# A change to a kernel

A Trainium2 kernel in raw Bass. Each change is traced through the code before it is run; then its result is given, and at the end why.

## The inputs

From the reference program:

~~~python
D_MODEL = 1024
BATCH = 1
SEQ = 512
DEPTH = 1
CHUNK = 64
D_MIX = D_MODEL
GM_GROUPS = 8
GM_GROUP_DIM = 64
GM_WIDTH = GM_GROUPS * GM_GROUP_DIM
GM_BLOCK = 128
DN_HEADS = 4
DN_HEAD_DIM = 128
DN_WIDTH = DN_HEADS * DN_HEAD_DIM
DN_CONV = 4
D_IN = 2 * GM_WIDTH + 4 * DN_WIDTH + 2 * DN_HEADS
D_FF = 2816
EPS = 1e-6
N_META = 16
BLOCK = 128
PAD = BLOCK - N_META
HEAD_DIM = 64
SB_HEADS = 8
SB_WIDTH = SB_HEADS * HEAD_DIM
SWA_Q_HEADS = 16
SWA_KV_HEADS = 2
SWA_GROUP = SWA_Q_HEADS // SWA_KV_HEADS
SWA_WIDTH = SWA_Q_HEADS * HEAD_DIM
SWA_KV_WIDTH = SWA_KV_HEADS * HEAD_DIM
WINDOW = 128
ROPE_THETA = 10000.0
RMS_EPS = 1e-6
SPLITS = (SB_WIDTH, SB_WIDTH, SB_WIDTH, SWA_WIDTH, SWA_KV_WIDTH, SWA_KV_WIDTH, SB_WIDTH, SWA_WIDTH, D_MODEL, D_MODEL)
IN_COLS = sum(SPLITS)
_drawn_inputs = setup_inputs
def setup_inputs(seed=0):
    out = dict(first_inputs(seed))
    for name, value in second_inputs(seed + 1).items():
        if name != "x":
            out[name + "_2"] = value
    return out
def setup_inputs(seed=0):
    import zlib
    import numpy as np
    out = dict(_drawn_inputs(seed))
    spreads = {}
    factors = {'gm_ln_g': 3.445,
     'gm_ln_b': 8.0,
     'dn_norm': 3.304,
     'ffn2_norm': 3.352,
     'norm_gain_2': 8.0,
     'attn_sinks_2': 8.0,
     'final_norm_gain_2': 2.702}
    for name, (base, spread) in spreads.items():
        noise = np.random.default_rng([zlib.crc32(name.encode()), seed]).standard_normal(out[name].shape)
        drawn = base * np.exp(spread * noise) if base else spread * noise
        out[name] = __import__('jax').numpy.asarray(drawn.astype(out[name].dtype))
    for name, factor in factors.items():
        out[name] = (out[name] * factor).astype(out[name].dtype)
    return out
~~~

## The kernel

This version passes the check below. Parts that the changes do not touch are left out, as marked.

~~~python
from contextlib import ExitStack
import numpy as np
import concourse.bass as bass
from concourse import mybir
P = 128
F32 = mybir.dt.float32
F32R = mybir.dt.float32r
ALU = mybir.AluOpType
ACT = mybir.ActivationFunctionType
AX_X = mybir.AxisListType.X
T = 512
D = 1024
KD = D // P
TT = T // P
FF = 2816
FP = FF // (2 * P)
SLAB = 2048
SC = SLAB // KD
META = 16
TM = META + T
CH = 64
NC = T // CH
H = 4
LEVELS = 6
GG = 8
HD = 64
# ... lines 27 to 31 left out
N_MIX = N_FFN1 + 3 * FP
# ... lines 33 to 39 left out
N_SLABS = N_OUT2 + 4
def constants():
    i, j = np.arange(P)[:, None], np.arange(P)[None, :]
    same = i // CH == j // CH
# ... lines 44 to 52 left out
    half = HD // 2
# ... lines 54 to 70 left out
def program(nc, a, out):
    with ExitStack() as ctx:
        sem = lambda name: ctx.enter_context(nc.semaphore(name))
        cursor = [(nc.sbuf_base + 31) // 32 * 32]
        def sb(name, shape, dt=F32):
            t = nc.alloc_sbuf_tensor_at(name, shape, dt, offset=cursor[0])
            cursor[0] += (4 * int(np.prod(shape[1:])) + 31) // 32 * 32
            return t
# ... lines 79 to 93 left out
        rtok = sb("rtok", [P, TT])
        sq = sb("sq", [P, 2, T])
        smalls_at = cursor[0]
        sumsq = sb("sumsq", [P, TM])
        gs = sb("gs", [P, 2, T])
        hf = sb("hf", [P, 2, T])
# ... lines 100 to 113 left out
        cumT, same, half0, half1 = (mixm[:, n] for n in range(4))
# ... lines 115 to 120 left out
        ya = sb("ya", [P, 4, T])
# ... lines 122 to 128 left out
        vb = sb("vb", [P, H, T])
# ... lines 130 to 143 left out
        vtok = sb("vtok", [P, TT, T])
# ... lines 145 to 163 left out
        yh = lambda k: ya_hi[:, k] if k < 4 else yb_hi[:, k - 4]
# ... lines 165 to 167 left out
        s_e, s_beta, s_a, s_t, s_g, s_ea = (sm[:, n] for n in range(6))
# ... lines 169 to 175 left out
        Qs = sb("Qs", [P, 4, T])
        Ks = sb("Ks", [P, 4, TM])
        Vs = sb("Vs", [P, TT, T])
# ... lines 179 to 183 left out
        Vw = sb("Vw", [P, TT, P])
        Vwm = sb("Vwm", [META, P])
        attm = sb("attm", [P, 1408])
        scan_mask, neg_diag, win_mask, meta_mask = attm[:, 0:512], attm[:, 512:640], attm[:, 640:896], attm[:, 896:1408]
# ... lines 188 to 192 left out
        cosT, sinT = ropec[:, 5 * P:5 * P + TM], ropec[:, 5 * P + TM:]
        kraw = sb("kraw", [P, TM])
        cursor[0] = work_at
# ... lines 196 to 201 stand in the diff
        cursor[0] = region
        g_lowt = sb("g_lowt", [P, 12, T])
# ... lines 204 to 209 left out
        assert cursor[0] <= nc.sbuf_usable_end
# ... lines 211 to 213 left out
        ost = sb("ost", [P, TT, D])
        gain_row = sb("gain_row", [P, D])
        gt = lambda t: g_lowt[:, t] if t < 12 else g_hight[:, t - 12]
        banks = [ctx.enter_context(nc.psum_tensor(f"bank{i}", [P, 512], F32)) for i in range(8)]
# ... lines 218 to 223 left out
        x_loaded = [sem(f"x_loaded{t}") for t in range(TT)]
        consts, hvec_in, rows_in, row0_in = sem("consts"), sem("hvec_in"), sem("rows_in"), sem("row0_in")
        slab_loaded = [sem("slab_loaded0"), sem("slab_loaded1")]
        hi_done, split_done = sem("hi_done"), sem("split_done")
        eighths = sem("eighths")
        xT_mm, x_ready, cols_ready = sem("xT_mm"), sem("x_ready"), sem("cols_ready")
        sq_done, acc_done, stat_mm, ln_done, rstd_done = (
            sem(s) for s in ("sq_done", "acc_done", "stat_mm", "ln_done", "rstd_done"))
        xhi_done, xlo_done, gain_done = sem("xhi_done"), sem("xlo_done"), sem("gain_done")
        rt_mm, rt_done, r4_st, r4_ln, f_done = sem("rt_mm"), sem("rt_done"), sem("r4_st"), sem("r4_ln"), sem("f_done")
        meta_act, meta_dve, meta_mm, meta_loaded = sem("meta_act"), sem("meta_dve"), sem("meta_mm"), sem("meta_loaded")
        out_done = sem("out_done")
        f_gate, f_up, f_silu, f_mul, f_hi, f_lo = (sem(s) for s in ("f_gate", "f_up", "f_silu", "f_mul", "f_hi", "f_lo"))
        mix_in, lnc_in = sem("mix_in"), sem("lnc_in")
        rw_done, conv_step, conv_done, qkv_done = sem("rw_done"), sem("conv_step"), sem("conv_done"), sem("qkv_done")
        ba_split, ba_mm, act_sm, dve_sm, cum_mm = sem("ba_split"), sem("ba_mm"), sem("act_sm"), sem("dve_sm"), sem("cum_mm")
        ws_mm, ws_done = sem("ws_mm"), sem("ws_done")
        l2sq, l2mm, l2rn, l2n, va_done = sem("l2sq"), sem("l2mm"), sem("l2rn"), sem("l2n"), sem("va_done")
        r_mm, kq_mm, kt_mm, vt_mm = sem("r_mm"), sem("kq_mm"), sem("kt_mm"), sem("vt_mm")
        rs_done, er_done, exp_done = sem("rs_done"), sem("er_done"), sem("exp_done")
        arg_done, at_done, qd_done, l_done, tok_done, vb_done = (
            sem(s) for s in ("arg_done", "at_done", "qd_done", "l_done", "tok_done", "vb_done"))
        ln_st, ln_act, ln_app = sem("ln_st"), sem("ln_act"), sem("ln_app")
        m_done, t_init, z_mm0, pp_mm, pp_copy, zt_mm, z_sub, t_sub = (
            sem(s) for s in ("m_done", "t_init", "z_mm0", "pp_mm", "pp_copy", "zt_mm", "z_sub", "t_sub"))
        nw_mm, nw_done, sgu_mm, ya_done = sem("nw_mm"), sem("nw_done"), sem("sgu_mm"), sem("ya_done")
        fz_ev = sem("fz_ev")
        vn_mm, vn_done, su_mm, s_done, o_mm, f_ev, ya_mul = (
            sem(s) for s in ("vn_mm", "vn_done", "su_mm", "s_done", "o_mm", "f_ev", "ya_mul"))
        ob_done, ob_sq, ob_mm, ob_rn, ob_nrm, yb_done, y_hi, y_lo = (
            sem(s) for s in ("ob_done", "ob_sq", "ob_mm", "ob_rn", "ob_nrm", "yb_done", "y_hi", "y_lo"))
        att_in, kr_mm, kr_st, kr_done, rot_mm, rp_st, rope_done = (
            sem(s) for s in ("att_in", "kr_mm", "kr_st", "kr_done", "rot_mm", "rp_st", "rope_done"))
        zm_mm, am_st, gm_st, z_mm, a_st, d_st, g_done, w_done, x_mm, e_done, pv_mm = (
            sem(s) for s in ("zm_mm", "am_st", "gm_st", "z_mm", "a_st", "d_st", "g_done", "w_done", "x_mm", "e_done", "pv_mm"))
        tm_done, wm_done, xm_mm, em_done, pvm_mm, o1_done, f2_ev = (
            sem(s) for s in ("tm_done", "wm_done", "xm_mm", "em_done", "pvm_mm", "o1_done", "f2_ev"))
        zsilu, bz_done = sem("zsilu"), sem("bz_done")
        z2_mm, s_st, s2_done, p2_done, n_st, pn_done, x2_mm, e2_done, pv2_mm, o2_done = (
# ... lines 263 to 269 stand in the diff
            return banks[(4 if s < 2 else 0) + t][:, SC * (s % 2):SC * (s % 2) + SC]
        def gain(q, d):
# ... lines 272 to 277 left out
        vwf = gs[:].rearrange("p a b -> p (a b)")[:, 0:TM]
        w3 = lambda u: (gs[:, 0], gs[:, 1], hf[:, 0])[u % 3]
        block = ctx.enter_context(nc.Block())
        @block.sync
        def _(sp):
# ... lines 283 to 287 left out
            def ffn(n0, wg, wu, wd):
# ... lines 289 to 291 left out
                if n0:
                    load(n0, g[:, :, 0:SC])
                load(n0 + 1, u[:, :, 0:SC])
                with sp.Fori(1, FP) as i:
                    load(n0 + 2 * i, g[:, :, bass.ds(i * SC, SC)], n0 % 2)
                    load(n0 + 2 * i + 1, u[:, :, bass.ds(i * SC, SC)], (n0 + 1) % 2)
# ... lines 298 to 343 left out
            for t in range(TT):
                sp.wait_ge(ost_v, 2 * t + 2)
                sp.dma_start(ov[t], ost[:, t]).then_inc(out_done, 16)
            sp.wait_ge(out_done, 16 * TT)
        @block.gpsimd
        def _(pool):
            parts = pool.alloc_register("high_parts")
            def split(n, slot, loads):
                pool.wait_ge(slab_loaded[slot], 16 * loads)
                if not isinstance(n, int) or n >= 2:
                    pool.wait_ge(eighths, 8 * (n - 1))
                done = n + 1
                if not isinstance(n, int):
                    pool.reg_add(parts, parts, 1)
                    done = parts
                nc.gpsimd.tensor_scalar(w_hi[:, slot], raw[:, slot], 1.0, 0.0, ALU.mult, ALU.add).then_inc(hi_done, 1)
                pool.wait_ge(hi_done, done)
                nc.gpsimd.tensor_tensor(w_lo[:, slot], raw[:, slot], w_hi[:, slot].bitcast(F32), ALU.subtract).then_inc(split_done, 1)
            pool.wait_ge(split_done, 1)
            split(1, 1, 1)
            def slabs(n0, n1):
                pool.reg_mov(parts, n0)
                with pool.Fori(n0 // 2, n1 // 2) as i:
                    split(2 * i, 0, i + 1)
                    split(2 * i + 1, 1, i + 1)
            last_before = N_MIX + 9
            assert N_SLABS % 2 and last_before % 2 == 0
            slabs(2, last_before)
            split(last_before, 0, last_before // 2 + 1)
            for h in range(H):
                e = (sq, hf)[h % 2]
                pool.wait_ge(rs_done, h + 1)
                if h >= 2:
                    pool.wait_ge(at_done, h - 1)
                    pool.wait_ge(l_done, h - 1)
                nc.gpsimd.tensor_tensor(quarters(e[:, 0]), quarters(gs[:, 0]), over4(neg_incl), ALU.add).then_inc(arg_done, 1)
                nc.gpsimd.tensor_tensor(quarters(e[:, 1]), over4(neg_strict), quarters(gs[:, 0]), ALU.subtract).then_inc(arg_done, 1)
            pool.wait_ge(ln_act, 2)
            pool.wait_ge(ln_st, 8)
            pool.wait_ge(lnc_in, 32)
            for t in range(TT):
                nc.gpsimd.tensor_scalar(vtok[:, t], vtok[:, t], mv[:, t, 0:1], rln[:, t:t + 1], ALU.subtract, ALU.mult).then_inc(ln_app, 1)
            for step, op in ((0, ALU.mult), (1, ALU.add)):
                for t in range(TT):
                    pool.wait_ge(ln_app, 4 * step + t + 1)
                    nc.gpsimd.tensor_tensor(vtok[:, t], vtok[:, t], lnc[:, step], op).then_inc(ln_app, 1)
            split(last_before + 1, 1, last_before // 2 + 1)
            slabs(last_before + 2, N_SLABS - 1)
            split(N_SLABS - 1, 0, N_SLABS // 2 + 1)
        @block.scalar
        def _(act):
            A = nc.scalar.activation
            def high(q, d):
                act.wait_ge(x_ready, 8 * q + d + 1)
                nc.scalar.mul(xn_hi[:, d, META:TM], xT[:, d], gain(q, d)).then_inc(xhi_done, 1)
            def square(q, d):
                if 8 * q + d >= 2:
                    act.wait_ge(acc_done, 8 * q + d - 1)
                A(sq[:, d % 2], xT[:, d], ACT.Square).then_inc(sq_done, 1)
            def root(q):
                act.preload_act_table_set("natural_log_exp_and_others")
                act.wait_ge(stat_mm, q + 1)
                A(rstd[:], banks[4][:], ACT.Ln, bias=epsc, scale=1.0 / D).then_inc(ln_done, 1)
                act.wait_ge(ln_done, q + 1)
                A(rstd[:], rstd[:], ACT.Exp, scale=-0.5).then_inc(rstd_done, 1)
# ... lines 409 to 413 left out
            def ffn(base):
                def pair(i, guard):
                    for f in range(2):
                        act.wait_ge(f_gate, base + 2 * i + f + 1)
                        A(gs[:, f], gs[:, f], ACT.Silu).then_inc(f_silu, 1)
                    for f in range(2):
                        act.wait_ge(f_mul, base + 2 * i + f + 1)
                        dst = h_hi[:, bass.ds(2 * i + f, 1), :] if guard else h_hi[:, f:f + 1, :]
                        nc.scalar.copy(dst.rearrange("p a t -> p (a t)"), hf[:, f]).then_inc(f_hi, 1)
                pair(0, False)
# ... lines 424 to 457 left out
            for j in range(12):
                if j == 8:
# ... lines 460 to 463 left out
                    A(hp(s_e), ba[:, 0:4], ACT.Exp, scale=-1.0).then_inc(act_sm, 1)
                    act.wait_ge(dve_sm, 2)
                    A(s_t, s_a, ACT.Abs).then_inc(act_sm, 1)
                    act.wait_ge(act_sm, 2)
                    A(s_t, s_t, ACT.Exp, scale=-1.0).then_inc(act_sm, 1)
                    act.wait_ge(act_sm, 3)
                    A(s_t, s_t, ACT.Ln, bias=1.0).then_inc(act_sm, 1)
                    A(s_ea[:, 0:4], hvec[:, 1], ACT.Exp).then_inc(act_sm, 1)
                    act.wait_ge(dve_sm, 7)
                    A(s_eg, s_c[:, 0], ACT.Exp).then_inc(act_sm, 1)
                    act.wait_ge(dve_sm, 9)
                    A(s_kd, s_kd, ACT.Exp).then_inc(act_sm, 1)
                    A(egl[:], s_c[:, 2:4], ACT.Exp).then_inc(act_sm, 1)
                    def l2_root(i):
# ... lines 478 to 480 left out
                        A(gs[:, i % 2], banks[4 + i % 2][:], ACT.Ln, bias=epsc).then_inc(l2rn, 1)
                        act.wait_ge(l2rn, 2 * i + 1)
                        A(gs[:, i % 2], gs[:, i % 2], ACT.Exp, scale=-0.5).then_inc(l2rn, 1)
                    for i in range(9):
                        if i < 8:
                            act.wait_ge(qkv_done, i + 1)
                            if i >= 2:
                                act.wait_ge(l2mm, i - 1)
                            A(sq[:, i % 2], qkv[:, i], ACT.Square).then_inc(l2sq, 1)
                        if i:
                            l2_root(i - 1)
# ... lines 492 to 503 stand in the diff
                    act.wait_ge(arg_done, 2 * h)
                    act.wait_ge(er_done, h)
                else:
                    act.wait_ge(l2n, 8)
                nc.scalar.copy(gs[:, 0], banks[2][:]).then_inc(rs_done, 1)
# ... lines 509 to 511 left out
                A(gs[:, 1], gs[:, 0], ACT.Exp).then_inc(er_done, 1)
                for part, bias in ((0, s_ngc), (1, s_c[:, 0])):
                    act.wait_ge(arg_done, 2 * h + part + 1)
                    for p in range(4):
# ... lines 516 to 521 stand in the diff
                    A(rln[:], mv[:, :, 1], ACT.Ln, bias=epsc).then_inc(ln_act, 1)
                    act.wait_ge(ln_act, 1)
                    A(rln[:], rln[:], ACT.Exp, scale=-0.5).then_inc(ln_act, 1)
                for level in range(1, LEVELS):
                    for hh in range(2):
# ... lines 527 to 529 left out
                            act.wait_ge(zt_mm, n - 1)
                        nc.scalar.copy(Pp[:, hh], banks[hh][:]).then_inc(pp_copy, 1)
            for h in range(H):
# ... lines 533 to 545 stand in the diff
                    act.wait_ge(ob_done, h + 1)
                    if h >= 2:
                        act.wait_ge(ob_mm, h - 1)
                    A(sq[:, h % 2], vb[:, h], ACT.Square).then_inc(ob_sq, 1)
                if h:
# ... lines 551 to 554 left out
                    A(gs[:, e % 2], banks[4 + e % 2][:], ACT.Ln, bias=epsc, scale=1.0 / P).then_inc(ob_rn, 1)
                    act.wait_ge(ob_rn, 2 * e + 1)
                    A(gs[:, e % 2], gs[:, e % 2], ACT.Exp, scale=-0.5).then_inc(ob_rn, 1)
            for h in range(H):
                act.wait_ge(yb_done, h + 1)
                nc.scalar.copy(yh(4 + h), vb[:, h]).then_inc(y_hi, 1)
            norm(2)
            ffn(2 * FP)
            for d in range(KD):
                high(3, d)
                act.wait_ge(acc_done, 24 + 2 * d)
                A(sq[:, 0], xT[:, d], ACT.Square).then_inc(sq_done, 1)
                A(sq[:, 1], xT[:, d], ACT.Square, scale=cols[:, V_FIN1 + d:V_FIN1 + d + 1]).then_inc(sq_done, 1)
            root(3)
            act.wait_ge(r4_st, 2)
            A(gs[:, 1], gs[:, 1], ACT.Ln, bias=epsc, scale=1.0 / D).then_inc(r4_ln, 1)
            act.wait_ge(r4_ln, 1)
            A(gs[:, 1], gs[:, 1], ACT.Exp, scale=-0.5).then_inc(r4_ln, 1)
            act.wait_ge(rt_done, 2)
            for s in range(2):
                for t in range(TT):
                    if t % 2 == 0:
                        act.wait_ge(eighths, 8 * (N_P2 + 4 + s) + 2 * t + 4)
                    nc.scalar.mul(Vs[:, t, s * SC:(s + 1) * SC], banks[4 + t // 2][:, SC * (t % 2):SC * (t % 2) + SC], rtok[:, t:t + 1]).then_inc(pt_ev, 1)
                nc.scalar.copy(Vm[:, s * SC:(s + 1) * SC], banks[6][0:META, 0:SC]).then_inc(pt_ev, 1)
            act.wait_ge(vw_mm, 2)
# ... lines 581 to 594 stand in the diff
                    n = (u % 4 + 1) * P
                    act.wait_ge(z_mm, u + 1)
                    if u >= 2:
                        act.wait_ge(g_done, u - 1)
                    A(sq[:, u % 2, 0:n], banks[u % 2][:, 0:n], ACT.Abs).then_inc(a_st, 1)
                    act.wait_ge(a_st, 3 * u + 1)
                    A(sq[:, u % 2, 0:n], sq[:, u % 2, 0:n], ACT.Exp, scale=-1.0).then_inc(a_st, 1)
                    act.wait_ge(a_st, 3 * u + 2)
                    A(sq[:, u % 2, 0:n], sq[:, u % 2, 0:n], ACT.Ln, bias=1.0).then_inc(a_st, 1)
                u = step - 1
                if 0 <= u < 32:
                    n = (u % 4 + 1) * P
                    act.wait_ge(g_done, u + 1)
                    A(w3(u)[:, 0:n], w3(u)[:, 0:n], ACT.Exp).then_inc(w_done, 1)
                    if u % 4 == 3:
                        h = u // 4
                        act.wait_ge(tm_done, h + 1)
                        A(wm[:, h % 2], wm[:, h % 2], ACT.Exp).then_inc(wm_done, 1)
                u = step - 2
                if 0 <= u < 32:
# ... lines 615 to 618 left out
                    nc.scalar.copy(wT[:, u % 2, 0:n], banks[2 + u % 2][:, 0:n]).then_inc(e_done, 1)
# ... lines 620 to 688 left out
        def _(dve):
# ... lines 690 to 717 left out
            def ffn(base, n0, q):
                def pair(i, guard):
# ... lines 720 to 858 left out
            for g in range(2):
                for hh in range(2):
# ... lines 861 to 866 left out
                    V.tensor_tensor(quarters(Tm[:, hh]), over4(ident), quarters(Mm[:, hh]), ALU.subtract).then_inc(t_init, 1)
                for hh in range(2):
                    h = 2 * g + hh
                    dve.wait_ge(z_mm0, h + 1)
                    V.tensor_tensor(quarters(Z[:, h]), over4(ident), quarters(banks[2 + hh][:]), ALU.subtract).then_inc(z_sub, 1)
                for level in range(LEVELS):
# ... lines 873 to 880 left out
                    for hh in range(2 if level else 0):
# ... lines 882 to 885 left out
                            dve.wait_ge(z_sub, g * 2 * LEVELS + hh + 1)
                        V.tensor_tensor(Z[:, h], Z[:, h], banks[2 + hh][:], ALU.subtract).then_inc(z_sub, 1)
# ... lines 888 to 894 stand in the diff
                        dve.wait_ge(ln_st, 4)
                        for t in range(TT):
                            V.bn_aggr(mv[:, t], st6[:, t]).then_inc(ln_st, 1)
            for m in range(4):
                dve.wait_ge(sgu_mm, m + 1)
                V.tensor_tensor(quarters(ya[:, m]), quarters(banks[m][:]), over4(bs[:, m]), ALU.add).then_inc(ya_done, 1)
            def ya_low(m):
                dve.wait_ge(y_hi, m + 1)
                V.tensor_tensor(yl(m), ya[:, m], yh(m).bitcast(F32), ALU.subtract).then_inc(y_lo, 1)
            for c in range(NC):
                r = slice(CH * (c % 2), CH * (c % 2) + CH)
                dve.wait_ge(vn_mm, c + 1)
                V.tensor_copy(vnew[r], banks[4][r]).then_inc(vn_done, 1)
                if c < NC - 1:
# ... lines 909 to 911 left out
                    else:
                        dve.wait_ge(s_done, c)
                        for h in range(H):
                            hc = slice(h * P, (h + 1) * P)
                            ins = V.scalar_tensor_tensor(out=S[:, (c + 1) % 2, hc], in0=S[:, c % 2, hc],
                                                         scalar=egl[:, c % 2, 4 * h + c // 2:4 * h + c // 2 + 1], in1=banks[5][:, hc],
                                                         op0=ALU.mult, op1=ALU.add)
                        ins.then_inc(s_done, 1)
                if 1 <= c <= 4:
                    dve.wait_ge(f_ev, c)
                    dve.wait_ge(ya_done, c)
# ... lines 923 to 936 stand in the diff
                                       op0=ALU.mult, op1=ALU.mult).then_inc(ob_nrm, 1)
                dve.wait_ge(ob_nrm, h + 1)
                dve.wait_ge(f_ev, 4 + h + 1)
                V.tensor_tensor(vb[:, h], vb[:, h], zT[:, h], ALU.mult).then_inc(yb_done, 1)
            for h in range(H):
                dve.wait_ge(y_hi, 4 + h + 1)
                dve.wait_ge(yb_done, h + 1)
                V.tensor_tensor(yl(4 + h), vb[:, h], yh(4 + h).bitcast(F32), ALU.subtract).then_inc(y_lo, 1)
            for m in range(KD + 1):
                if m < KD:
                    dve.wait_ge(eighths, 8 * N_OUT1 + 4 * m + 4)
                    V.tensor_tensor(xT[:, m], xT[:, m], banks[m % 4][:], ALU.add).then_inc(x_ready, 1)
# ... lines 949 to 952 left out
            V.tensor_tensor(gs[:, 1], banks[5][:], rstd[:], ALU.mult).then_inc(r4_st, 1)
            dve.wait_ge(r4_st, 1)
            V.tensor_tensor(gs[:, 1], gs[:, 1], rstd[:], ALU.mult).then_inc(r4_st, 1)
            V.memset(factor[:, 0:META], 1.0).then_inc(f_done, 1)
            dve.wait_ge(r4_ln, 2)
            V.tensor_tensor(factor_t, rstd[:], gs[:, 1], ALU.mult).then_inc(f_done, 1)
            dve.wait_ge(f_done, 2)
            for j in range(4):
                dve.wait_ge(eighths, 8 * N_P2 + 4 * j + 4)
                V.scalar_tensor_tensor(out=Qs[:, j], in0=banks[j][:], scalar=0.125, in1=factor_t, op0=ALU.mult, op1=ALU.mult).then_inc(pq_ev, 1)
                if j == 0:
                    token_factor(2)
            for j in range(6):
                dst = Ks[:, j] if j < 4 else kraw[:] if j == 4 else vwf
# ... lines 967 to 976 left out
            def rope_k(g):
# ... lines 978 to 985 left out
                for half in range(2):
                    hc = slice(264 * half, 264 * half + 264)
                    dve.wait_ge(kr_st, 4 * g + 2 * half + 2)
                    V.tensor_tensor(Kw[:, g, hc], Kw[:, g, hc], hf[:, half, 0:264], ALU.add).then_inc(kr_done, 1)
            def q_ev(j):
                dve.wait_ge(eighths, 8 * (N_P2 + 7) + 4 * j + 4)
# ... lines 992 to 994 left out
                else:
                    dve.wait_ge(vw_mm, 2)
                V.scalar_tensor_tensor(out=gs[:, j % 2], in0=banks[j % 2][:], scalar=0.125, in1=factor_t, op0=ALU.mult, op1=ALU.mult).then_inc(pq_ev, 1)
            rope_k(0)
            q_ev(0)
            for j in range(8):
# ... lines 1001 to 1003 left out
                dve.wait_ge(pq_ev, 16 + j + 1)
# ... lines 1005 to 1008 left out
                V.tensor_tensor(hf[:, j % 2], banks[(6, 4)[j % 2]][:], sinT[:, META:], ALU.mult).then_inc(rp_st, 1)
                V.tensor_tensor(Qw[:, j], gs[:, j % 2], cosT[:, META:], ALU.mult).then_inc(rp_st, 1)
                dve.wait_ge(rp_st, 2 * j + 2)
                V.tensor_tensor(Qw[:, j], Qw[:, j], hf[:, j % 2], ALU.add).then_inc(rope_done, 1)
                if j == 0:
                    rope_k(1)
# ... lines 1015 to 1032 stand in the diff
                    bank = banks[u % 2]
                    dve.wait_ge(a_st, 3 * u + 3)
                    if u >= 1:
                        dve.wait_ge(d_st, 4 * u)
                    V.scalar_tensor_tensor(out=hf[:, 1, 0:n], in0=bank[:, 0:n], scalar=0.0, in1=sq[:, u % 2, 0:n], op0=ALU.max, op1=ALU.add).then_inc(d_st, 1)
# ... lines 1038 to 1041 left out
                    V.tensor_tensor_scan(w[:, ::-1], hf[:, 1, 0:n][:, ::-1], scan_mask[:, T - n:T][:, ::-1], 0.0, ALU.add, ALU.mult).then_inc(d_st, 1)
# ... lines 1043 to 1045 left out
                    V.tensor_tensor(w, bank[:, 0:n], w, ALU.subtract).then_inc(d_st, 1)
                    dve.wait_ge(d_st, 4 * u + 4)
                    V.tensor_tensor(w[:, n - P:n], w[:, n - P:n], neg_diag, ALU.add).then_inc(g_done, 1)
                    if u % 4 == 3:
# ... lines 1050 to 1056 stand in the diff
                if u >= 10 and u % 8 == 2:
                    j = (u - 10) // 8
                    dve.wait_ge(pvm_mm, 2 * j + 2)
                    V.tensor_copy(Qs[:, j], banks[4][:]).then_inc(o1_done, 1)
            V.tensor_scalar(tiny[:, 32:48], sinks[:], -1.0, None, ALU.mult).then_inc(s_st, 1)
            for j in range(4):
                dve.wait_ge(zsilu, j + 1)
                dve.wait_ge(o1_done, j + 1)
                V.tensor_tensor(zs[:, j], zs[:, j], Qs[:, j], ALU.mult).then_inc(bz_done, 1)
            for step in range(32 + 4):
                v = step
                if v < 32:
# ... lines 1069 to 1076 left out
                    elif v == 0:
                        dve.wait_ge(x_mm, 32)
                    V.tensor_tensor(s2, b2, win_mask[:, o:].unsqueeze(1).to_broadcast([P, 2, 256 - o]), ALU.add).then_inc(s_st, 1)
# ... lines 1080 to 1147 left out
        def _(pe):
# ... lines 1149 to 1184 left out
            def ffn(base, n0, q):
                def pair(i, first):
# ... lines 1187 to 1240 left out
            pe.wait_ge(x_loaded[TT - 1], 16)
            for d in range(KD - 1):
                turn(TT - 1, d, True)
            pe.wait_ge(cols_ready, 1)
            for t in range(TT):
                turn(t, KD - 1, t == TT - 1)
# ... lines 1247 to 1254 left out
            def lengths(i0):
                for i in range(i0, min(i0 + 2, 8)):
                    pe.wait_ge(l2sq, i + 1)
                    if i < 2:
                        pe.wait_ge(dve_sm, 7)
                    else:
                        pe.wait_ge(l2rn, 2 * i - 3)
                    mm1(banks[4 + i % 2][:], ones, sq[:, i % 2], start=True, stop=True).then_inc(l2mm, 1)
            for j in range(12):
                n, f = N_MIX + j // 2, j % 2
# ... lines 1265 to 1268 left out
                if j >= 4:
                    pe.wait_ge(rw_done, j - 3)
# ... lines 1271 to 1276 stand in the diff
                if j >= 9:
                    lengths(4 * j - 36)
# ... lines 1279 to 1287 left out
                if j == 3:
                    pe.wait_ge(ba_split, 4)
                    for k in range(KD):
                        c = slice(8 * k, 8 * k + P)
                        ins = three(banks[4][:], wba_hi[:, c], wba_lo[:, c], xn_hi[:, k, META:TM], xn_lo[:, k, META:TM], k == 0, k == KD - 1)
                    ins.then_inc(ba_mm, 1)
                if j == 6:
                    pe.wait_ge(dve_sm, 1)
# ... lines 1296 to 1306 stand in the diff
                    w = slice(k * SC, (k + 1) * SC)
                    o = bank[:, c0:c0 + SC]
                    mm1(o, xn_hi[:, k, c], w_hi[:, n % 2, w], start=k == 0, stop=False)
                    mm1(o, xn_hi[:, k, c], w_lo[:, n % 2, w], start=False, stop=False)
# ... lines 1311 to 1336 stand in the diff
                    ins = nc.tensor.transpose(banks[6][:, c], vT(h)[:, c], ident)
                ins.then_inc(vt_mm, 1)
                if h:
                    pe.wait_ge(l_done, h)
                for c in pair:
                    ins = mm1(banks[3][:, c], kT(h)[:, c], kT(h)[:, c], start=True, stop=True)
# ... lines 1343 to 1348 stand in the diff
                    pe.wait_ge(m_done, g * LEVELS * 2 + hh + 1)
                    if g:
                        pe.wait_ge(z_sub, 2 * LEVELS - 1 + hh)
                    for c in pair:
                        ins = nc.tensor.transpose(banks[2 + hh][:, c], Mm[:, hh, c], ident)
                    ins.then_inc(z_mm0, 1)
                for level in range(1, LEVELS):
                    last = level == LEVELS - 1
                    for hh in range(2):
# ... lines 1358 to 1363 left out
                        for c in pair:
                            ins = mm1(banks[hh][:, c], Mm[:, hh, c], Z[:, h, c], start=True, stop=True)
                        ins.then_inc(pp_mm, 1)
                    for hh in range(2):
# ... lines 1368 to 1372 left out
                        elif g:
# ... lines 1374 to 1377 left out
                        for c in pair:
# ... lines 1379 to 1515 left out
            def rotate_q(j):
                pe.wait_ge(pq_ev, 16 + j + 1)
# ... lines 1518 to 1521 left out
                mm1(banks[(6, 4)[j % 2]][:], rot_q, gs[:, j % 2], start=True, stop=True).then_inc(rot_mm, 1)
            pe.wait_ge(pq_ev, 16)
# ... lines 1524 to 1526 left out
            for j in range(8):
                if j >= 2:
                    pe.wait_ge(pq_ev, 16 + j - 1)
# ... lines 1530 to 1537 left out
            def gate_steps(count):
                for i in range(gate_at[0], gate_at[0] + count):
# ... lines 1540 to 1542 left out
                            pe.wait_ge(f2_ev, t - 1)
                        else:
                            pe.wait_ge(rope_done, 8)
# ... lines 1546 to 1558 stand in the diff
                    h, t = u // 4, u % 4
                    r, j, n = slice(HD * (h % 2), HD * (h % 2) + HD), h // 2, (t + 1) * P
                    if u >= 2:
                        pe.wait_ge(g_done, u - 1)
                    else:
                        pe.wait_ge(pq_ev, 24)
                    mm1(banks[u % 2][:, 0:n], Qs[r, j, t * P:(t + 1) * P], Ks[r, j, META:META + n], start=True, stop=True).then_inc(z_mm, 1)
                    gate_steps(1)
                u = step - 2
                if 0 <= u < 32:
# ... lines 1569 to 1575 left out
                    if t == 3:
# ... lines 1577 to 1579 left out
                        for b in range(TT):
                            ins = nc.tensor.transpose(banks[5][0:META, b * P:(b + 1) * P], wm[:, h % 2, b * META:(b + 1) * META], ident)
# ... lines 1582 to 1585 left out
                if 0 <= u < 32:
                    h, t = u // 4, u % 4
                    r, hc = slice(HD * (h % 2), HD * (h % 2) + HD), slice(HD * h, HD * h + HD)
# ... lines 1589 to 1718 left out
~~~

## The check

Each version is built for the chip and then run in the instruction-level simulator with its race detector on. The run must end, and the outputs must be finite and agree with the reference within bounds. A version can fail by a data race, a semaphore race, a deadlock, NaN or inf, wrong values, a read of memory that it has not written, or a refusal by the build. The simulator fills memory that was never written with NaN and refuses most reads of bytes that still belong to an earlier tile. The race detector takes semaphore waits and drains, with what follows from them, as order. Queue order serves between TensorE's matmuls and transposes, except in the row-tile case below; on another engine it does not order a compute instruction's write after an earlier compute instruction's read, whatever the distance. It also counts as data races, when nothing orders them, two engines on one PSUM bank and 32-partition quadrant, reads included; two matmuls from different row tiles of one tiling mode into one bank and quadrant; and two Pool instructions in which different Q7 cores both read or both write the same 16 partitions, the cores being counted from each operand's start partition. A wait on an engine's compute instruction covers its earlier compute instructions. Most reads of SBUF or PSUM bytes last written under another tensor's name are refused, padding included.

## Change 1, to the kernel above

~~~diff
--- before.py
+++ after.py
@@ -196,6 +196,7 @@
         wT = sb("wT", [P, 2, T])
         argm = sb("argm", [P, T])
         ctok = sb("ctok", [P, 32])
+        kblk = sb("kblk", [P, 4, 2 * META])
         wm = sb("wm", [P, 2, HD])
         wTm = sb("wTm", [META, T])
         assert cursor[0] <= nc.sbuf_usable_end
@@ -263,7 +264,7 @@
             sem(s) for s in ("z2_mm", "s_st", "s2_done", "p2_done", "n_st", "pn_done", "x2_mm", "e2_done", "pv2_mm", "o2_done"))
         a_hi, a_lo, sb_ev, sw_st, mg_done, mghi_done, mglo_done = (
             sem(s) for s in ("a_hi", "a_lo", "sb_ev", "sw_st", "mg_done", "mghi_done", "mglo_done"))
-        vw_mm = sem("vw_mm")
+        vw_mm, vg_done, kb_done = sem("vw_mm"), sem("vg_done"), sem("kb_done")
         pq_ev, pt_ev, th_done = sem("pq_ev"), sem("pt_ev"), sem("th_done")
         fsq_done, fsum_done, fln_done, ost_v = sem("fsq_done"), sem("fsum_done"), sem("fln_done"), sem("ost_v")
         def out_bank(s, t):
@@ -492,12 +493,12 @@
                     act.preload_act_table(ACT.Silu)
                 act.wait_ge(conv_done, j + 1)
                 A(qkv[:, j], hf[:, j % 2], ACT.Silu).then_inc(qkv_done, 1)
-            for b in range(4):
-                act.wait_ge(eighths, 8 * (N_MIX + 6) + 4 * b + 4)
-                for t in range(2 * (b % 2), 2 * (b % 2) + 2):
-                    A(vtok[:, t, (b // 2) * SC:(b // 2 + 1) * SC], banks[(6, 7, 0, 1)[b]][:, (t % 2) * SC:(t % 2 + 1) * SC],
-                      ACT.Gelu_apprx_tanh, scale=rtok[:, t:t + 1]).then_inc(va_done, 1)
             act.preload_act_table_set("natural_log_exp_and_others")
+            def gate_ev(j):
+                t = j % 4
+                act.wait_ge(eighths, 8 * (N_MIX + 6) + 2 * j + 2)
+                nc.scalar.mul(vtok[:, t, (j // 4) * SC:(j // 4 + 1) * SC], banks[(7, 0, 1, 7)[j // 2]][:, (j % 2) * SC:(j % 2 + 1) * SC],
+                              rtok[:, t:t + 1]).then_inc(va_done, 1)
             for h in range(H):
                 act.wait_ge(r_mm, h + 1)
                 if h:
@@ -516,6 +517,11 @@
                         e = (sq, hf)[h % 2][:, part, p * P:(p + 1) * P]
                         A(e, e, ACT.Exp,
                           bias=bias[:, 4 * h + p:4 * h + p + 1]).then_inc(exp_done, 1)
+                for j in ((0, 1), (2, 3), (4,), (5, 6, 7))[h]:
+                    gate_ev(j)
+            act.wait_ge(va_done, 8)
+            for t in range(TT):
+                A(vtok[:, t], vtok[:, t], ACT.Gelu_apprx_tanh).then_inc(vg_done, 1)
             for g in range(2):
                 if g:
                     act.wait_ge(ln_st, 8)
@@ -533,13 +539,14 @@
                 act.wait_ge(nw_mm, h + 1)
                 nc.scalar.mul(kb[:, h], banks[6 + h % 2][:], -1.0).then_inc(nw_done, 1)
             for c in range(NC):
+                if c >= 4:
+                    act.wait_ge(ya_mul, 4)
+                    nc.scalar.copy(yh(c - 4), ya[:, c - 4]).then_inc(y_hi, 1)
                 act.wait_ge(fz_ev, c + 1)
                 if c < 4:
                     A(gs[:, c % 2], gs[:, c % 2], ACT.Gelu_apprx_tanh).then_inc(f_ev, 1)
                 else:
                     A(zT[:, c - 4], zT[:, c - 4], ACT.Silu).then_inc(f_ev, 1)
-                    act.wait_ge(ya_mul, 4)
-                    nc.scalar.copy(yh(c - 4), ya[:, c - 4]).then_inc(y_hi, 1)
             act.preload_act_table_set("natural_log_exp_and_others")
             for h in range(H + 1):
                 if h < H:
@@ -581,14 +588,13 @@
             nc.scalar.copy(Vw[:].rearrange("p a b -> p (a b)"), banks[4][:]).then_inc(pt_ev, 1)
             nc.scalar.copy(Vwm[:], banks[6][0:META, 0:P]).then_inc(pt_ev, 1)
             act.preload_act_table_set("natural_log_exp_and_others")
-            for half in range(2):
-                act.wait_ge(zm_mm, half + 1)
-                A(sq[:, 0, 256 * half:256 * half + 256], banks[2 + half][:, 0:256], ACT.Abs).then_inc(am_st, 1)
+            act.wait_ge(zm_mm, 1)
+            A(sq[:, 0], banks[2][:], ACT.Abs).then_inc(am_st, 1)
+            act.wait_ge(am_st, 1)
+            A(sq[:, 0], sq[:, 0], ACT.Exp, scale=-1.0).then_inc(am_st, 1)
             act.wait_ge(am_st, 2)
-            A(sq[:, 0], sq[:, 0], ACT.Exp, scale=-1.0).then_inc(am_st, 1)
-            act.wait_ge(am_st, 3)
             A(sq[:, 0], sq[:, 0], ACT.Ln, bias=1.0).then_inc(am_st, 1)
-            act.wait_ge(gm_st, 2)
+            act.wait_ge(gm_st, 1)
             for step in range(32 + 3):
                 u = step
                 if u < 32:
@@ -888,7 +894,7 @@
                         if level < LEVELS - 1:
                             V.tensor_tensor(Tm[:, hh], Tm[:, hh], banks[4 + hh][:], ALU.subtract).then_inc(t_sub, 1)
                     if g == 0 and level in (2, 3):
-                        dve.wait_ge(va_done, 8)
+                        dve.wait_ge(vg_done, TT)
                         for t in range(2 * level - 4, 2 * level - 2):
                             V.bn_stats(st6[:, t], vtok[:, t]).then_inc(ln_st, 1)
                     if g == 0 and level == 4:
@@ -923,14 +929,15 @@
                     V.tensor_tensor(ya[:, c - 1], ya[:, c - 1], gs[:, (c - 1) % 2], ALU.mult).then_inc(ya_mul, 1)
                 if c > 4:
                     ya_low(c - 5)
+                if c == NC - 1:
+                    ya_low(3)
+                    dve.wait_ge(o_mm, NC)
+                    for h in range(H):
+                        V.tensor_copy(vb[:, h], banks[h][:]).then_inc(ob_done, 1)
                 dve.wait_ge(eighths, 8 * (N_MIX + 8) + 4 * c + 4)
                 if 2 <= c < 4:
                     dve.wait_ge(ya_mul, c - 1)
                 V.tensor_tensor(gs[:, c % 2] if c < 4 else zT[:, c - 4], banks[6 + c % 2][:], rstd[:], ALU.mult).then_inc(fz_ev, 1)
-            dve.wait_ge(o_mm, NC)
-            for h in range(H):
-                V.tensor_copy(vb[:, h], banks[h][:]).then_inc(ob_done, 1)
-            ya_low(3)
             for h in range(H):
                 dve.wait_ge(ob_rn, 2 * h + 2)
                 V.scalar_tensor_tensor(out=vb[:, h], in0=vb[:, h], scalar=cols[:, V_DN:V_DN + 1], in1=gs[:, h % 2],
@@ -1015,18 +1022,20 @@
             def gate_ev(t):
                 dve.wait_ge(eighths, 8 * (N_P2 + 11) + 4 * t + 4)
                 V.tensor_tensor(zs[:, t] if t < 12 else gt(t - 12), banks[6 + t % 2][:], factor_t, ALU.mult).then_inc(f2_ev, 1)
-            dve.wait_ge(am_st, 4)
+            V.memset(kblk[:], 0.0).then_inc(kb_done, 1)
+            dve.wait_ge(kb_done, 1)
+            dve.wait_ge(pq_ev, 12)
+            for half in range(2):
+                r = slice(HD * half, HD * half + HD)
+                V.tensor_copy(kblk[r, :, META * half:META * half + META], Ks[r, :, 0:META]).then_inc(kb_done, 1)
+            dve.wait_ge(am_st, 3)
             dve.wait_ge(rope_done, 8)
-            for half in range(2):
-                c = slice(256 * half, 256 * half + 256)
-                V.scalar_tensor_tensor(out=hf[:, 0, c], in0=banks[2 + half][:, 0:256], scalar=0.0, in1=sq[:, 0, c], op0=ALU.max, op1=ALU.add).then_inc(gm_st, 1)
+            V.scalar_tensor_tensor(out=hf[:, 0], in0=banks[2][:], scalar=0.0, in1=sq[:, 0], op0=ALU.max, op1=ALU.add).then_inc(gm_st, 1)
+            dve.wait_ge(gm_st, 1)
+            V.tensor_tensor_scan(gs[:, 0, ::-1], meta_mask[:, ::-1], hf[:, 0, ::-1], 0.0, ALU.mult, ALU.add).then_inc(gm_st, 1)
             dve.wait_ge(gm_st, 2)
-            V.tensor_tensor_scan(gs[:, 0, ::-1], meta_mask[:, ::-1], hf[:, 0, ::-1], 0.0, ALU.mult, ALU.add).then_inc(gm_st, 1)
+            V.tensor_tensor(argm[:], banks[2][:], gs[:, 0], ALU.subtract).then_inc(gm_st, 1)
             dve.wait_ge(gm_st, 3)
-            for half in range(2):
-                c = slice(256 * half, 256 * half + 256)
-                V.tensor_tensor(argm[:, c], banks[2 + half][:, 0:256], gs[:, 0, c], ALU.subtract).then_inc(gm_st, 1)
-            dve.wait_ge(gm_st, 5)
             for u in range(32 + 4):
                 if u < 32:
                     n = (u % 4 + 1) * P
@@ -1050,7 +1059,7 @@
                         h = u // 4
                         if h >= 2:
                             dve.wait_ge(xm_mm, h - 1)
-                        V.tensor_tensor(wm[:, h % 2].rearrange("p (a b) -> p a b", a=4), argm[:, 256 * (h % 2) + 64 * (h // 2):256 * (h % 2) + 64 * (h // 2) + 64].rearrange("p (a b) -> p a b", a=4),
+                        V.tensor_tensor(wm[:, h % 2].rearrange("p (a b) -> p a b", a=4), argm[:].rearrange("p (j t h m) -> p j h t m", j=4, t=4, h=2)[:, h // 2, h % 2],
                                         ctok[:, 4 * h:4 * h + 4].unsqueeze(2).to_broadcast([P, 4, META]), ALU.subtract).then_inc(tm_done, 1)
                 if u < 32 and (3 * u + 3) // 8 > 3 * u // 8:
                     gate_ev(3 * u // 8)
@@ -1271,6 +1280,11 @@
                 else:
                     pe.wait_ge(x_ready, 8 + 5 + j)
                 feature_steps(n, f, 0, 4, banks[j % 4])
+                if j == 9:
+                    pe.wait_ge(dve_sm, 6)
+                    for i, w in enumerate((cumT, same, half0, half1)):
+                        ins = mm1(banks[5][:, 16 * i:16 * i + 16], w, s_g, start=True, stop=True)
+                    ins.then_inc(cum_mm, 1)
                 if j >= 10:
                     lengths(4 * j - 38)
                 feature_steps(n, f, 4, KD, banks[j % 4])
@@ -1296,11 +1310,6 @@
                     for t in range(TT):
                         ins = nc.tensor.transpose(banks[5][:, 8 * t:8 * t + 8], baf[:, t * P:(t + 1) * P], ident[0:8, 0:8])
                     ins.then_inc(ba_mm, 1)
-                if j == 8:
-                    pe.wait_ge(dve_sm, 6)
-                    for n, w in enumerate((cumT, same, half0, half1)):
-                        ins = mm1(banks[5][:, 16 * n:16 * n + 16], w, s_g, start=True, stop=True)
-                    ins.then_inc(cum_mm, 1)
             def token_tile(n, t, bank, c0):
                 c = slice(META + t * P, META + (t + 1) * P)
                 for k in range(KD):
@@ -1311,26 +1320,32 @@
                     ins = mm1(o, xn_lo[:, k, c], w_hi[:, n % 2, w], start=False, stop=k == KD - 1)
                     if k % 4 == 3:
                         ins.then_inc(eighths, 1)
-            for j in range(8):
+            def gate_tile(j):
                 n, t = N_MIX + 6 + j // 4, j % 4
                 if t == 0:
                     pe.wait_ge(split_done, n + 1)
-                    pe.wait_ge(ws_done, 2) if j == 0 else pe.wait_ge(rw_done, 12)
-                token_tile(n, t, banks[(6, 7, 0, 1)[j // 2]], SC * (j % 2))
+                if j == 0:
+                    pe.wait_ge(ws_done, 2)
+                elif j == 6:
+                    pe.wait_ge(va_done, 2)
+                token_tile(n, t, banks[(7, 0, 1, 7)[j // 2]], SC * (j % 2))
+            pair = [slice(p * P, (p + 1) * P) for p in range(4)]
+            gate_tile(0)
+            gate_tile(1)
             pe.wait_ge(l2n, 8)
-            pe.wait_ge(va_done, 4)
+            pe.wait_ge(rw_done, 12)
             for h in range(H):
                 if h:
                     pe.wait_ge(rs_done, h)
                 for p in range(4):
                     ins = mm1(banks[2][:, p * P:(p + 1) * P], s_g[:, 4 * h + p:4 * h + p + 1].to_broadcast([P, P]), cumT, start=True, stop=True)
                 ins.then_inc(r_mm, 1)
-                pair = [slice(p * P, (p + 1) * P) for p in range(4)]
                 if h:
                     pe.wait_ge(tok_done, 2 * h)
                 for c in pair:
                     ins = nc.tensor.transpose(banks[5][:, c], kT(h)[:, c], ident)
                 ins.then_inc(kt_mm, 1)
+                pe.wait_ge(qkv_done, 8 + h + 1)
                 if h:
                     pe.wait_ge(vb_done, h)
                 for c in pair:
@@ -1343,6 +1358,9 @@
                 for c in pair:
                     ins = mm1(banks[4][:, c], kT(h)[:, c], qT(h)[:, c], start=True, stop=True)
                 ins.then_inc(kq_mm, 1)
+                for j in ((2, 3), (4,), (5,), (6, 7))[h]:
+                    gate_tile(j)
+            pe.wait_ge(va_done, 8)
             for g in range(2):
                 for hh in range(2):
                     h = 2 * g + hh
@@ -1546,13 +1564,11 @@
                     feature_steps(N_P2 + 11 + t // 2, t % 2, k, k + 1, banks[6 + t % 2])
                 gate_at[0] += count
             pe.wait_ge(kr_done, 4)
+            pe.wait_ge(kb_done, 3)
             for i in range(4 * TT):
-                j, t, c = i // TT, i % TT, i * META
-                for half in range(2):
-                    r = slice(HD * half, HD * half + HD)
-                    ins = mm1(banks[2 + half][:, c:c + META], Qs[r, j, t * P:(t + 1) * P], Ks[r, j, 0:META], start=True, stop=True)
-                    if i == 4 * TT - 1:
-                        ins.then_inc(zm_mm, 1)
+                j, t, c = i // TT, i % TT, i * 2 * META
+                ins = mm1(banks[2][:, c:c + 2 * META], Qs[:, j, t * P:(t + 1) * P], kblk[:, j], start=True, stop=True)
+            ins.then_inc(zm_mm, 1)
             for step in range(32 + 3):
                 u = step
                 if u < 32:
~~~

### Trace

1. The hunks, in the diff's order.
- SBUF: adds `kblk` [P, 4, 32] F32, 512 bytes per partition.
- Semaphores: adds `vg_done` and `kb_done`.
- ACT: the four `Gelu_apprx_tanh` evacuations are removed, and `gate_ev(j)` is defined with banks (7, 0, 1, 7) and `va_done`.
- ACT head loop: calls `gate_ev` at the end of each h, then four gelus in place on `vtok` incrementing `vg_done`.
- ACT chunk loop: the `yh` copies move ahead of the `fz_ev` wait.
- ACT meta gate: one 512-wide Abs on bank 2, three `am_st` increments.
- DVE statistics: wait on `vg_done` instead of `va_done`.
- DVE chunk loop: `ya_low(3)` and the `vb` copies move into c = 7.
- DVE meta gate: fills `kblk`, then works on bank 2 alone, `gm_st` ending at 3; the view of `argm` changes.
- PE: the `cum_mm` matmuls move from the end of j = 8 to the middle of j = 9.
- PE: the gate tiles become `gate_tile(j)`, spread through the head loop.
- PE: meta scores become 16 matmuls into bank 2 with a block operand.
The Pool program has no hunk.

2. `kblk`: `V.memset(kblk[:], 0.0)` writes every byte under its own name, DVE waits `kb_done` 1, and two copies fill rows 0 to 63, columns 0 to 15, and rows 64 to 127, columns 16 to 31. Both operands of each copy start on the same partition, 0 or 64. PE waits `kb_done` 3 before reading. A [128, 32] moving operand and a 32-column output are legal for TensorE. Writer and reader are ordered; the SBUF total cannot be formed from the printed lines.

3. `cum_mm`: `pe.wait_ge(dve_sm, 6)` still precedes the matmuls into bank 5, and the open group at j = 9 is in `banks[1]`. The loop variable is now `i`, so `n` survives for the second `feature_steps`. Does `lengths(0)` at j = 9 need these sums? It waits `dve_sm` 7 and is issued after the second `feature_steps`, hence after `cum_mm`. The DVE lines that wait on `cum_mm` are left out.

4. Counts of `eighths`. `token_tile` increments when `k % 4 == 3`; with KD = 8 that is two per tile, so a slab of four tiles gives 8. Slab N_MIX+6 is tiles 0 to 3, slab N_MIX+7 tiles 4 to 7. The new wait `8 * (N_MIX + 6) + 2 * j + 2` is met when tile j ends: j = 0 gives +2, j = 3 gives +8, j = 7 gives +16. That last value is 8·(N_MIX+8), which agrees with the old b = 3 wait and with the base of the later `fz_ev` wait. The counts are right.

5. Who else waits on `eighths`? Pool's `split(n, ...)` waits `8 * (n - 1)`, to free the slot of slab n−2. `slabs(2, last_before)` covers n up to N_MIX+8, since `last_before = N_MIX + 9`. Taken one by one:
- split(N_MIX+7) needs 8·(N_MIX+6), the end of the twelve feature columns.
- split(N_MIX+8) needs 8·(N_MIX+7), the end of tile 3.
- split(N_MIX+9), the separate call `split(last_before, 0, ...)`, needs 8·(N_MIX+8), the end of tile 7.
Only after that call does Pool enter `for h in range(H)`, where `arg_done` is incremented. So no `arg_done` increment exists until gate tile 7 has finished on PE. In the code before the change this was harmless, since all eight tiles preceded the PE head loop.

6. Question: can PE now reach tile 7 without `arg_done`? The new order on PE is tiles 0 and 1, then h = 0 followed by tiles 2 and 3, h = 1 followed by tile 4, h = 2 followed by tile 5, h = 3 followed by tiles 6 and 7.
- h = 0: `r_mm` reaches 1, and ACT performs `nc.scalar.copy(gs[:, 0], banks[2][:]).then_inc(rs_done, 1)`, so `rs_done` = 1.
- ACT goes on to `act.wait_ge(arg_done, 2 * h + part + 1)`, which for h = 0, part = 0 is `arg_done` ≥ 1. Pool is still ahead of its loop, so ACT stops there.
- PE h = 1 waits `rs_done` ≥ 1, which is met. It then waits `tok_done` 2, `vb_done` 1 and `l_done` 1; their DVE lines are left out.
- Even if those pass, PE h = 2 opens with `pe.wait_ge(rs_done, h)`, that is `rs_done` ≥ 2. The second increment is in ACT's h = 1 trip, behind the stalled `arg_done` wait.

7. The cycle is therefore: PE at h = 2 at the latest waits for ACT's `rs_done` 2; ACT at h = 0 waits for Pool's `arg_done` 1; Pool in `split(last_before)` waits for `eighths` at 8·(N_MIX+8); that count needs tiles 6 and 7, which PE issues after h = 3. At that stop PE has issued at most tiles 0 to 4, a count of at most 8·(N_MIX+6)+10, six short. Could another increment fill the gap? The gate count was exact in step 4, and the next `eighths` users, the `fz` features, follow the head loop on PE. The ACT queue is strict FIFO by the Trainium skill's TensorE page, and a sequencer stopped at a wait issues nothing later. The cycle does not depend on timing.

8. The waits of the removed block. `pe.wait_ge(va_done, 4)` used to protect banks 6 and 7 before the head loop. Now bank 6 is no longer a gate bank, and tile 6's return to bank 7 waits `va_done` 2, which covers evacuations 0 and 1. Tiles 2 to 5 use banks 0 and 1 after `rw_done` 12. The `vt` transposes wait `qkv_done` 8 + h + 1, so 9 to 12, all produced before ACT's head loop. No conflict appears earlier than the cycle.

9. Later places, briefly. `gelu` reads `vtok` after `va_done` 8, and DVE waits `vg_done` 4. At c = 7 DVE runs `ya_low(2)` and `ya_low(3)`, needing `y_hi` 4; ACT issues `yh(3)` at c = 7 before its `fz_ev` 8 wait, so that reordering is consistent. Meta columns: c = 32·i with i = 4j + t, 16 per half, matching `"p (j t h m)"`. `am_st` ends at 3 and `gm_st` at 3. None of these is reached.

10. Weighing: the only fault found is the circular wait among PE, ACT and Pool in the mixer's head loop. It is certain on every schedule, and the printed lines up to it show no earlier race or refusal. The forecast is that the run stops there, with Pool never starting its argument loop.

Verdict before the run: it deadlocks (chance of passing: 3 in 100).

### Result

The version deadlocked.

~~~text
DeadlockException: Deadlock detected!
simulate(): machine quiescent with 56 timeline(s) still parked — deadlock:
  core 0 I-225: parked on SemWait { wait: SyncWait { sync_type: semaphore, id: 111, ant_name: Some("split_done"), wait_mode: sem_ge_imm, wait_value: Some(43), wait_reg: None }, receive_overhead_ns: 0 }
  core 0 I-2397: parked on SemWait { wait: SyncWait { sync_type: semaphore, id: 164, ant_name: Some("exp_done"), wait_mode: sem_ge_imm, wait_value: Some(4), wait_reg: None }, receive_overhead_ns: 11 }
  core 0 I-415: parked on SemWait { wait: SyncWait { sync_type: semaphore, id: 112, ant_name: Some("eighths"), wait_mode: sem_ge_imm, wait_value: Some(328), wait_reg: None }, receive_overhead_ns: 35 }
  core 0 I-5468: parked on SemWait { wait: SyncWait { sync_type: semaphore, id: 168, ant_name: Some("l_done"), wait_mode: sem_ge_imm, wait_value: Some(1), wait_reg: None }, receive_overhead_ns: 29 }
[cut]
~~~

## Trying a fix

Steps 5 to 7 found this cycle. With N_MIX = 33, Pool's `split(last_before, ...)` holds the `eighths` 328 wait; PE's `l_done` 1 wait caps the count at 320. `exp_done` 4 (likely DVE) follows from missing `arg_done`; `split_done` 43 is that split's own product.

~~~diff
--- before.py
+++ after.py
@@ -371,5 +371,4 @@
             assert N_SLABS % 2 and last_before % 2 == 0
             slabs(2, last_before)
-            split(last_before, 0, last_before // 2 + 1)
             for h in range(H):
                 e = (sq, hf)[h % 2]
@@ -380,4 +379,5 @@
                 nc.gpsimd.tensor_tensor(quarters(e[:, 0]), quarters(gs[:, 0]), over4(neg_incl), ALU.add).then_inc(arg_done, 1)
                 nc.gpsimd.tensor_tensor(quarters(e[:, 1]), over4(neg_strict), quarters(gs[:, 0]), ALU.subtract).then_inc(arg_done, 1)
+            split(last_before, 0, last_before // 2 + 1)
             pool.wait_ge(ln_act, 2)
             pool.wait_ge(ln_st, 8)
@@ -497,5 +497,5 @@
             def gate_ev(j):
                 t = j % 4
-                act.wait_ge(eighths, 8 * (N_MIX + 6) + 2 * j + 2)
+                act.wait_ge(eighths, 8 * (N_MIX + 6) + 4 * (j // 2) + 4)
                 nc.scalar.mul(vtok[:, t, (j // 4) * SC:(j // 4 + 1) * SC], banks[(7, 0, 1, 7)[j // 2]][:, (j % 2) * SC:(j % 2 + 1) * SC],
                               rtok[:, t:t + 1]).then_inc(va_done, 1)
~~~

Pool's head loop now precedes the split that needs tile 7, while split 41 needs only tile 3, issued after h = 0. A hidden race goes too: evacuations 4 and 6 waited only for their own tile while PE could write tile 5 or 7 into the same bank; the pair count orders them. Evacuation 4 needs PE's h = 2, which appears independent of it. Left-out waits and the enlarged attention region remain the risk. Chance of passing: 80 in 100.

The patched version passed the check.

The pass confirms that moving the split behind Pool's head loop cures the cycle, and that evacuation 4 can wait for tile 5, which the forecast guessed across left-out lines. It does not prove the pair count alone; no chip ran it. Given up: slab 42's split no longer precedes that loop, and ACT's h = 2 trip cannot end before tile 5. A `va_done` wait before PE's tiles 5 and 7 could order the banks instead.

## Why change 1 failed

The rule is in the code: a queue stopped at a wait issues nothing after it, and a split may wait only for PE work that needs nothing from Pool's later instructions. Before the change all eight gate tiles preceded PE's head loop, which protected Pool's order.

A second rule covers the other mend. The check counts two engines on one PSUM bank and quadrant as a race, even at different columns, so an evacuation and the other tile of its bank must be ordered: either both tiles finish before the evacuation, or the second tile is held back until it is done. The removed block waited for a pair in `4 * b + 4`.

A chip would hang on the cycle too: the Trainium skill's page on debugging hangs names unsatisfiable waits as a cause.

The trace in hindsight. Steps 5 to 7 decided it. PE stopped earlier than step 7's bound, in h = 1 after tile 3, eight short; step 6 left this open because DVE lines are left out. The result settles that `tok_done` 2 and `vb_done` 1 passed.

Step 1 is false: "the four `Gelu_apprx_tanh` evacuations"; four trips of two make eight.

Steps 4 and 8 missed a fault behind the deadlock: `gate_ev(4)` waits only for tile 4 while PE may write tile 5 into bank 1, and `gate_ev(6)` meets tile 7 in bank 7. The first four evacuations are ordered by `r_mm`, issued after their pair. The trace named no second fault. The patched version raises these waits to the pair count; no run had the reordered Pool program with the old waits, so the race was read from the code and not seen.

To carry over. When PE work that frees a weight slot is moved into a loop that needs another engine's results, check whether that engine must first pass a wait for the freed slot, and compute the wait's value against the tiles issued by then.
